# A change to a kernel

A Trainium2 kernel in raw Bass. Each change is traced through the code before it is run; then its result is given, and at the end why.

## The inputs

From the reference program:

~~~python
D_MODEL = 1024
BATCH = 1
SEQ = 512
DEPTH = 2
DEC_BATCH = 1
DEC_SEQ = 32
PAST_LEN = 128
CHUNK = 64
N_EVEN = (DEPTH + 1) // 2
N_ODD = DEPTH // 2
ALPHA = (2 * DEPTH) ** 0.25
BETA = (8 * DEPTH) ** -0.25
LN_EPS = 1e-5
D_MIX = D_MODEL
GLA_HEADS = 4
GLA_DV = D_MIX // 2 // GLA_HEADS
GLA_DK = GLA_DV // 2
GLA_GATE_RANK = 16
GLA_GATE_TAU = 16.0
POOL_GROUPS = 4
POOL_WIDTH = D_MIX // 2
POOL_CH = POOL_WIDTH // POOL_GROUPS
POOL_WINDOWS = (2, 4, 8, 16)
POOL_HIST = 15
D_IN_EVEN = 2 * GLA_HEADS * GLA_DK + 2 * GLA_HEADS * GLA_DV + GLA_GATE_RANK + POOL_WIDTH
MLA_HEADS = 8
MLA_NOPE = 64
MLA_ROPE = 32
MLA_V = 64
MLA_Q_RANK = 256
MLA_KV_RANK = 128
ROPE_THETA = 10000.0
ATTN_Q_BLOCK = 128
MLA_SCALE = (MLA_NOPE + MLA_ROPE) ** -0.5
GMLP_GROUPS = 4
GMLP_WIDTH = D_MIX - MLA_HEADS * MLA_V
GMLP_CH = GMLP_WIDTH // GMLP_GROUPS
GMLP_CHUNK = 128
D_IN_ODD = MLA_Q_RANK + MLA_KV_RANK + MLA_ROPE + 2 * GMLP_WIDTH
N_GROUPS = 4
EXPERTS_PER_GROUP = 8
TOP_K = 2
~~~

The reference program's inputs, by name, type and shape:

~~~text
x_prompt: float32 [1, 512, 1024]
x_sample: float32 [1, 32, 1024]
state_gla: float32 [1, 1, 4, 64, 128]
state_pool: float32 [1, 1, 15, 512]
cache_mla_ckv: float32 [1, 1, 128, 128]
cache_mla_kpe: float32 [1, 1, 128, 32]
w_in_even: float32 [1, 1024, 2064]
w_gate_up: float32 [1, 16, 256]
b_gate: float32 [1, 256]
gla_norm_g: float32 [1, 128]
pool_w: float32 [1, 4, 128, 128]
pool_scale: float32 [1, 512]
w_out_even: float32 [1, 1024, 1024]
w_in_odd: float32 [1, 1024, 1440]
mla_q_norm_g: float32 [1, 256]
mla_w_uq: float32 [1, 256, 768]
mla_kv_norm_g: float32 [1, 128]
mla_w_uk: float32 [1, 128, 512]
mla_w_uv: float32 [1, 128, 512]
gmlp_norm_g: float32 [1, 512]
gmlp_norm_b: float32 [1, 512]
gmlp_ws: float32 [1, 4, 128, 128]
gmlp_bs: float32 [1, 4, 128]
w_out_odd: float32 [1, 1024, 1024]
ln_mix_g: float32 [2, 1024]
ln_mix_b: float32 [2, 1024]
router_group_w: float32 [2, 1024, 4]
router_group_b: float32 [2, 4]
router_expert_w: float32 [2, 1024, 32]
router_expert_b: float32 [2, 32]
expert_w1: float32 [2, 32, 1024, 256]
expert_w3: float32 [2, 32, 1024, 256]
expert_w2: float32 [2, 32, 256, 1024]
ln_ffn_g: float32 [2, 1024]
ln_ffn_b: float32 [2, 1024]
~~~

## The kernel

This version passes the check below. Parts that the changes do not touch are left out, as marked.

~~~python
import concourse.bass as bass
from concourse import mybir
from contextlib import ExitStack
import numpy as np
F32 = mybir.dt.float32
I32 = mybir.dt.int32
U32 = mybir.dt.uint32
ALU = mybir.AluOpType
ACT = mybir.ActivationFunctionType
AX = mybir.AxisListType
P = 128
DM = 1024
KT = DM // P
SEQ, DEC, PAST = 512, 32, 128
TOK = SEQ + DEC
ROWS = [128, 128, 128, 128, 32]
NT = len(ROWS)
# ... lines 18 to 20 left out
NE, DE = 32, 256
NG, EPG = 4, 8
SLOTS = 64
OVER = 2 * TOK // SLOTS + 1
MAXB = NE + OVER
# ... lines 26 to 31 stand in the diff
AW, MW = QR + P + MR, 512
SCALE = float((MN + MR) ** -0.5)
GH, GK, GV, GR = 4, 64, 128, 16
def put(table, name, array):
    a = np.zeros((P, array.shape[1]), np.float32)
    a[:array.shape[0]] = array
    table[name] = a
def constant_table():
    c = {}
    i = np.arange(P)
    put(c, "ident", np.eye(P))
    put(c, "tri_strict", (i[:, None] < i[None, :]) * 1.0)
# ... lines 44 to 54 stand in the diff
    chunk = i // 64
    put(c, "gate_sum", ((i[:, None] <= i[None, :]) & (chunk[:, None] == chunk[None, :])) / 16.0)
# ... lines 57 to 61 left out
        before = (i[:, None] - P) > (i[None, :] - w)
# ... lines 63 to 66 left out
    pos = np.concatenate([np.arange(SEQ), PAST + np.arange(DEC)])
    pos = np.concatenate([pos, np.zeros(NT * P - TOK)]).astype(np.float32)
    ang = (pos[:, None] * inv[None, :]).astype(np.float32).reshape(NT, P, 16).transpose(1, 0, 2)
# ... lines 70 to 76 stand in the diff
    at, places = 0, {}
    for g in ("all", "route", "even", "rope"):
        first = at
# ... lines 80 to 84 left out
class Constants:
    def __init__(self, nc, ctx, S, group, name):
        first, width = S.places["group " + group]
        self.places, self.tile = S.places, ctx.enter_context(nc.sbuf_tensor(name, [P, width], F32))
        self.source = S.d["constants"][:, first:first + width]
# ... lines 90 to 92 left out
class Stage(ExitStack):
    def __init__(self, nc, prefix):
        super().__init__()
        self.nc, self.prefix, self.sems = nc, prefix, []
    def sb(self, name, shape, dt=F32):
        return self.enter_context(self.nc.sbuf_tensor(self.prefix + name, shape, dt))
    def sem(self, name):
        self.sems.append(self.nc.alloc_semaphore(self.prefix + "s_" + name))
        return self.sems[-1]
# ... lines 102 to 107 left out
class Chain:
    def __init__(self, sem):
        self.sem, self.n = sem, 0
    def inc(self, ins):
        ins.then_inc(self.sem, 1)
        self.n += 1
        return self.n
class Norm:
    def __init__(self, nc, sb, sem, name, ring=2, by_act=False):
        self.nc, self.ring = nc, ring
        self.by_act = by_act
        if by_act:
            self.neg, self.shift = sb(name + "_neg", [P, ring]), sb(name + "_shift", [P, ring])
            self.shifted, self.gained = sem(name + "_shifted"), sem(name + "_gained")
        self.g, self.b = sb(name + "_g", [P, DM]), sb(name + "_b", [P, DM])
        self.st, self.mv = sb(name + "_st", [P, ring, 12]), sb(name + "_mv", [P, ring, 2])
        self.ve, self.rstd = (sb(name + s, [P, ring]) for s in ("_ve", "_rstd"))
        self.var, self.root, self.centred, self.scaled, self.done = (sem(name + s) for s in ("_var", "_root", "_centred", "_scaled", "_done"))
        self.chain = Chain(sem(name + "_dve"))
    def link(self, dve, ins):
        dve.wait_ge(self.chain.sem, self.chain.inc(ins))
# ... lines 129 to 137 left out
        V, i = self.nc.vector, t % self.ring
# ... lines 139 to 147 left out
        V, i = self.nc.vector, t % self.ring
        V.scalar_tensor_tensor(src[0:n, :], src[0:n, :], self.mv[0:n, i, 0:1], self.g[0:n, :], ALU.subtract, ALU.mult).then_inc(self.centred, 1)
    def finish(self, dve, t, n, src, dst):
        V, i = self.nc.vector, t % self.ring
# ... lines 152 to 154 left out
    def scalar(self, act, t, n, src=None):
        A, i = self.nc.scalar, t % self.ring
# ... lines 157 to 177 left out
class Weights(Stage):
    W13, W2 = KT * 2 * DE, 2 * DM
    def __init__(self, nc, S, layer):
        super().__init__(nc, f"w{layer}_")
        self.S, self.layer, self.more = S, layer, None
        self.in13 = [self.sem(f"in13_{j}") for j in range(NBUF)]
        self.in2 = [self.sem(f"in2_{j}") for j in range(NBUF)]
    def place(self, m):
        return m % NBUF
    def turn(self, m):
        return m // NBUF + 1
# ... lines 189 to 195 left out
    def load13(self, sp, e, j):
        for i, name in enumerate(("expert_w1", "expert_w3")):
            sp.dma_start(self.w13(j)[:, i, :, :, :], self.S.d[name][self.layer, bass.ds(e, 1), :, :].rearrange("e (h p k) n -> p (e h) k n", h=2, k=4)).then_inc(self.in13[j], 16)
    def load2(self, sp, e, j):
        sp.dma_start(self.w2(j), self.S.d["expert_w2"][self.layer, bass.ds(e, 1), :, :].rearrange("e (p f) n -> p (e f) n", f=2)).then_inc(self.in2[j], 16)
    def load_first(self, sp, places):
# ... lines 202 to 207 stand in the diff
        for h, bank in enumerate((lower, upper)):
            for k in rows:
# ... lines 210 to 220 left out
        ins = V.scalar_tensor_tensor(s[0:n, cols], x_tok[0:n, t, cols], ALPHA, y, ALU.mult, ALU.add)
# ... lines 222 to 226 left out
    for _ in range(3):
# ... lines 228 to 231 left out
    def __init__(self, nc, sb, sem, name, ring):
        self.nc, self.ring = nc, ring
        self.g, self.b = sb(name + "_g", [P, DM]), sb(name + "_b", [P, DM])
        self.st, self.mv, self.rstd = sb(name + "_st", [P, ring, 12]), sb(name + "_mv", [P, ring, 2]), sb(name + "_rstd", [P, ring])
        self.half, self.tmp = sb(name + "_half", [P, ring]), sb(name + "_tmp", [P, ring])
        self.done = sem(name + "_done")
        self.chain = Chain(sem(name + "_dve"))
    def link(self, dve, ins):
        dve.wait_ge(self.chain.sem, self.chain.inc(ins))
    def statistics(self, dve, i, n, src):
        V, r = self.nc.vector, i % self.ring
# ... lines 243 to 248 left out
        V, r = self.nc.vector, i % self.ring
# ... lines 250 to 254 left out
        for h, bank in enumerate((lower, upper)):
# ... lines 256 to 262 left out
def even_mixer(nc, S, W):
    bank, x_tok, ident = S.bank, S.x_tok, S.ident("ident")
# ... lines 265 to 268 left out
    ORDER = [0, 4, 1, 2, 3]
    PLACE = [ORDER.index(t) for t in range(NT)]
# ... lines 271 to 276 stand in the diff
        w = [S.shared[:, c * KT * 512:(c + 1) * KT * 512].rearrange("p (k n) -> p k n", k=KT) for c in range(4)]
        wg = sb("wg", [P, KT, GR])
        wo = sb("wo", [P, KT, DM])
        xT = sb("xT", [P, KT, TOK])
# ... lines 281 to 303 left out
        rs, rh, rq = sb("rs", [P, GH]), sb("rh", [P, GH]), sb("rq", [P, GH])
# ... lines 305 to 308 left out
        ln = RowNorm(nc, sb, sem, "mix", 2)
# ... lines 310 to 312 left out
        w_in = [sem(f"w_in{c}") for c in range(4)]
        wo_in = sem("wo_in")
        p_xT, a_xT, p_g, a_g = sem("p_xT"), sem("a_xT"), sem("p_g"), sem("a_g")
        p_in, in_sb = sem("p_in"), sem("in_sb")
        p_z, a_gate, d_la, p_b, d_d, a_exp, d_q, p_s, d_s = (sem(x) for x in ("p_z", "a_gate", "d_la", "p_b", "d_d", "a_exp", "d_q", "p_s", "d_s"))
        p_k2, a_k2, p_mix, a_mix, p_pool, a_pool = (sem(x) for x in ("p_k2", "a_k2", "p_mix", "a_mix", "p_pool", "a_pool"))
        p_sps, p_oc, d_st, a_sq, a_er, d_o, p_c, a_c = (sem(x) for x in ("p_sps", "p_oc", "d_st", "a_sq", "a_er", "d_o", "p_c", "a_c"))
        p_y, d_y, d_zero, d_gn = sem("p_y"), sem("d_y"), sem("d_zero"), sem("d_gn")
        dch, ach = Chain(sem("d_chain")), Chain(sem("a_chain"))
        block = ctx.enter_context(nc.Block(no_gpsimd_drain=True))
        D = S.d
        @block.sync
        def _(sp):
            sp.dma_start(S.ident.tile[:], S.ident.source).then_inc(c_in, 16)
            sp.dma_start(x_tok[:, 0:2, :], D["x_prompt"][0, 0:256, :].rearrange("(t p) d -> p t d", p=P)).then_inc(x_in[0], 16)
            sp.dma_start(x_tok[:, 2:4, :], D["x_prompt"][0, 256:512, :].rearrange("(t p) d -> p t d", p=P)).then_inc(x_in[1], 16)
            sp.dma_start(x_tok[0:DEC, 4, :], D["x_sample"][0]).then_inc(x_in[2], 16)
            win = D["w_in_even"][0].rearrange("(k p) n -> p k n", p=P)
            sp.dma_start(wg[:], win[:, :, GCOL:GCOL + GR]).then_inc(g_in, 16)
            for c in range(4):
# ... lines 333 to 338 stand in the diff
                src = state_s if j == 1 else state
                for h in range(2):
                    sp.dma_start(dst[0, 0].rearrange("(m h) k v -> h k m v", h=2)[h], src[64 * h:64 * h + 64, :, h, :]).then_inc(S.out_done, 16)
            for j, t in enumerate(ORDER):
                sp.wait_ge(ln.done, j + 1)
# ... lines 344 to 347 left out
        def _(act):
# ... lines 349 to 399 left out
            for j, t in enumerate(ORDER):
# ... lines 401 to 433 left out
                ins.then_inc(a_sq, 1)
                if ahead:
# ... lines 436 to 441 stand in the diff
            def link(ins):
                dve.wait_ge(dch.sem, dch.inc(ins))
# ... lines 444 to 519 left out
        def _(pool):
            for j, dst in ((1, S.o["pool_state_sample"]), (4, S.o["pool_state_prompt"])):
                n = ROWS[ORDER[j]]
                pool.wait_ge(in_sb, 4 * j + 4)
                pool.dma_start(dst[0, 0], xp[n - 15:n, j % 4, :]).then_inc(S.out_pool, 16)
            pool.wait_ge(S.out_pool, 32)
        @block.tensor
        def _(pe):
# ... lines 528 to 611 left out
            for j, t in enumerate(ORDER):
# ... lines 613 to 676 left out
                pe.wait_ge(d_o, j + 1)
                pe.wait_ge(a_pool, j + 1)
                for m in range(4):
# ... lines 680 to 685 stand in the diff
    FIRST, FW = [0, AW, AW + MW], [AW, MW, MW]
    KPOS = [0, 128, 256, 384, SEQ + PAST]
    with Stage(nc, "m1_") as ctx:
        sb = ctx.sb
        qT = sb("qT", [P, MH, TOK])
        kT = sb("kT", [P, MH, KEYS])
        val = sb("val", [P, NT + 1, MH * MV])
# ... lines 693 to 740 left out
            dch, ach, gch = Chain(sem("d_chain")), Chain(sem("a_chain")), Chain(sem("g_chain"))
# ... lines 742 to 837 left out
                def link(ins):
                    dve.wait_ge(dch.sem, dch.inc(ins))
# ... lines 840 to 1001 left out
        with Stage(nc, "m1a_") as ac:
# ... lines 1003 to 1011 left out
            free = S.shared[:, 2 * (W.W13 + W.W2):]
            catP = free[:, 0:KT * P].rearrange("p (k n) -> p k n", k=KT)
            ln = RowNorm(nc, ab, sem, "mix", 2)
            wo_in, ln_in = sem("wo_in"), sem("ln_in")
# ... lines 1016 to 1021 stand in the diff
            N_ITEMS = len(items)
            block = ac.enter_context(nc.Block(no_gpsimd_drain=True))
            @block.sync
            def _(sp):
# ... lines 1026 to 1031 stand in the diff
                    sp.dma_start(S.x_rows.rearrange("(t h) c -> t (h c)", h=2)[t * P:t * P + n, :], x_tok[0:n, t, :]).then_inc(S.x_stored, 16)
            @block.tensor
            def _(pe):
# ... lines 1035 to 1041 left out
                def turn(i):
                    t, h = items[i]
                    n = ROWS[t]
                    pe.wait_ge(a_p, i + 1)
                    if i >= 2:
                        pe.wait_ge(d_pT, i - 1)
                    for b, (_, at, rows) in enumerate(KB[t]):
                        mm = T.transpose(bank[3 + i % 2][0:rows, b * P:b * P + n], pr[0:n, i % 3, b * P:b * P + rows], ident[0:n, 0:n])
                    mm.then_inc(p_pT, 1)
# ... lines 1051 to 1112 left out
                pe.wait_ge(a_u, NT)
                sample_products(range(4, 8))
# ... lines 1115 to 1120 stand in the diff
                def turned_u(t, source):
                    n = ROWS[t]
# ... lines 1123 to 1132 left out
                for i, (t, h) in enumerate(items):
# ... lines 1134 to 1140 left out
                        turned_u(t - 1, 6)
                    if t >= 1 and h == 3:
# ... lines 1143 to 1148 stand in the diff
                def link(ins):
                    dve.wait_ge(dch.sem, dch.inc(ins))
# ... lines 1151 to 1211 left out
            def _(pool):
                pool.wait_ge(ln.done, NT)
def moe(nc, S, W):
    bank, x_tok, ident, gates = S.bank, S.x_tok, S.ident("ident"), S.gates
    layer, place, turn = W.layer, W.place, W.turn
    LAST = [place(PEELED), place(PEELED + 1)]
    L = f"l{layer}_"
    with Stage(nc, L) as ctx:
        sb = ctx.sb
        W.more = sb("more", [P, (NBUF - 2) * (W.W13 + W.W2)])
# ... lines 1222 to 1234 stand in the diff
            gi = rb("r_gi", [P, NT, 8], U32)
            gsel = rb("r_gsel", [P, NT])
            pen = rb("r_pen", [P, NT, NG])
            em = rb("r_em", [P, NT, NE])
# ... lines 1239 to 1243 left out
            dv = rb("r_dv", [P, NT])
            ed = rb("r_ed", [P, NT])
# ... lines 1246 to 1263 stand in the diff
            nblk = rb("r_nblk", [NE, 1])
            nblkb = rb("r_nblkb", [NE, P])
            bend = rb("r_bend", [NE, 1])
            cmpb = rb("r_cmpb", [NE, OVER])
            base = rb("r_base", [P, NE])
# ... lines 1269 to 1423 stand in the diff
                link(V.tensor_scalar(tmp1[:, 0:OVER // 2], C("pairs")[0:1, :], nb1[:], None, ALU.is_lt))
                link(V.reduce_sum(nb1[:], tmp1[:, 0:OVER // 2], AX.X))
                V.tensor_scalar(meta[:, MAXB:MAXB + 1], nb1[:], 2.0, float(NE - 4), ALU.mult, ALU.add)
# ... lines 1427 to 1445 stand in the diff
            sil = eb("e_sil", [SLOTS, 2, DE])
# ... lines 1447 to 1459 stand in the diff
                for m in range(NBUF, PEELED + 2):
                    j = place(m)
# ... lines 1462 to 1472 left out
                        W.load2(sp, e, LAST[j])
            @block.gpsimd
# ... lines 1475 to 1483 stand in the diff
                    pool.wait_ge(xT_ps, m + 1)
                    nc.gpsimd.tensor_copy(gcur[:, j:j + 1], gidx[:, bass.ds(m, 1)]).then_inc(g_cp, 1)
                    pool.wait_ge(g_cp, m + 1)
                    pool.sem_inc(going, 1)
# ... lines 1488 to 1645 left out
def combine(nc, S, layer, turned=None):
    bank, x_tok, ident, gates = S.bank, S.x_tok, S.ident("ident"), S.gates
    with Stage(nc, f"c{layer}_") as cc:
        cb, cs = cc.sb, cc.sem
        yin = cb("y", [P, 3, 2, DM])
        s = cb("s", [P, NT, DM])
        ln = Norm(nc, cb, cs, "ffn", ring=NT, by_act=True)
        y_in = [cs(f"y_in{j}") for j in range(3)]
        ln_w, summed, first, p_xT, a_xT = cs("ln_w"), cs("summed"), cs("first"), cs("p_xT"), cs("a_xT")
        block = cc.enter_context(nc.Block(no_gpsimd_drain=True))
# ... lines 1656 to 1674 left out
            def turn(t):
                n = ROWS[t]
                for h in range(2):
                    act.wait_ge(p_xT, 2 * t + h + 1)
                    A.activation(turned[0][:, 4 * h:4 * h + 4, t * P:t * P + n],
                                 bank[(2 * t + h) % 4][:].rearrange("p (k n) -> p k n", k=4)[:, :, 0:n], ACT.Copy).then_inc(a_xT, 1)
# ... lines 1681 to 1689 left out
        def _(dve):
            V = nc.vector
            for t, n in enumerate(ROWS):
                src = s[0:n, t, :]
# ... lines 1694 to 1700 stand in the diff
                ln.vector(dve, t, n, s[:, t, :], x_tok[:, t, :])
        @block.gpsimd
        def _(pool):
            pool.wait_ge(ln_w, 32)
            for t, n in enumerate(ROWS):
                ln.pool(pool, t, n, s[:, t, :], x_tok[:, t, :])
            pool.wait_ge(ln.done, NT)
# ... lines 1708 to 1722 left out
        S = State()
        S.d, S.o, S.places = d, o, places
        S.x_tok = ctx.enter_context(nc.sbuf_tensor("x_tok", [P, NT, DM], F32))
        S.ident = Constants(nc, ctx, S, "all", "ident")
        S.bank = [ctx.enter_context(nc.psum_tensor(f"bank{i}", [P, 512], F32)) for i in range(8)]
        S.shared = ctx.enter_context(nc.sbuf_tensor("shared", [P, max(4 * KT * 512, 2 * (Weights.W13 + Weights.W2) + KT * TOK)], F32))
        S.gates = ctx.enter_context(nc.sbuf_tensor("gates", [P, NT, 2], F32))
        S.out_done = ctx.enter_context(nc.semaphore("out_done"))
        S.x_stored = ctx.enter_context(nc.semaphore("x_stored"))
        S.out_pool = ctx.enter_context(nc.semaphore("out_pool"))
        S.x_rows = nc.dram_tensor("x_rows", [2 * TOK, HALF], F32, kind="Internal").ap()
        S.y_rows = nc.dram_tensor("y_rows", [4 * TOK, HALF], F32, kind="Internal").ap()
        S.y_pairs = S.y_rows.rearrange("(t k h) c -> t k (h c)", k=2, h=2)
        S.OUT_ODD = 16 * (4 + 2 * NT + 1)
# ... lines 1737 to 1745 left out
            def _(sp):
                sp.wait_ge(S.out_done, S.OUT_ODD + 16 * NT)
                sp.wait_ge(S.out_pool, 32)
# ... lines 1749 to 1776 left out
~~~

## The check

Each version is built for the chip and then run in the instruction-level simulator with its race detector on. The run must end, and the outputs must be finite and agree with the reference within bounds. A version can fail by a data race, a semaphore race, a deadlock, NaN or inf, wrong values, a read of memory that it has not written, or a refusal by the build. The simulator fills memory that was never written with NaN and refuses most reads of bytes that still belong to an earlier tile. The race detector takes semaphore waits and drains, with what follows from them, as order. Queue order serves between TensorE's matmuls and transposes, except in the row-tile case below; on another engine it does not order a compute instruction's write after an earlier compute instruction's read, whatever the distance. It also counts as data races, when nothing orders them, two engines on one PSUM bank and 32-partition quadrant, reads included; two matmuls from different row tiles of one tiling mode into one bank and quadrant; and two Pool instructions in which different Q7 cores both read or both write the same 16 partitions, the cores being counted from each operand's start partition. A wait on an engine's compute instruction covers its earlier compute instructions. Most reads of SBUF or PSUM bytes last written under another tensor's name are refused, padding included.

## Change 1, to the kernel above

~~~diff
--- before.py
+++ after.py
@@ -26,6 +26,8 @@
 NBUF = 6
 PEELED = 28
 BIG = 1e30
+ABSENT = 131072.0
+ORDERS = [[4, 0, 1, 2, 3], [0, 1, 2, 3, 4]]
 HALF = DM // 2
 MH, MN, MR, MV = 8, 64, 32, 64
 QW, QR = MN + MR, 256
@@ -44,11 +46,11 @@
     put(c, "tri_incl", (i[:, None] <= i[None, :]) * 1.0)
     put(c, "ones", np.ones((P, P)))
     put(c, "iota", np.tile(np.arange(P)[None, :], (P, 1)))
-    put(c, "iota_slot", np.tile((np.arange(P) % SLOTS)[None, :], (P, 1)))
     tok = np.arange(NT)[None, :] * P + i[:, None]
     valid = tok < TOK
     put(c, "valid", valid * 1.0)
-    put(c, "assignment", ((2 * tok[:, :, None] + np.arange(2) + 1) * valid[:, :, None]).reshape(P, 2 * NT))
+    for layer, order in enumerate(ORDERS):
+        put(c, f"assignment{layer}", (4 * tok[:, order, None] + 2 * np.arange(2) - ABSENT).reshape(P, 2 * NT))
     put(c, "fills", np.tile(np.arange(9)[None, :] * SLOTS, (P, 1)))
     put(c, "pairs", np.tile(np.arange(OVER // 2)[None, :] * 2.0, (P, 1)))
     put(c, "half", (i[:, None] >= SLOTS) * 1.0)
@@ -70,7 +72,7 @@
     put(c, "upto", (i[:, None] <= i[None, :]) * 1.0)
     put(c, "cos", np.cos(ang).reshape(P, NT * 16))
     put(c, "sin", np.sin(ang).reshape(P, NT * 16))
-    groups = {"all": ["ident"], "route": ["tri_strict", "tri_incl", "ones", "iota", "iota_slot", "valid", "assignment", "fills", "pairs", "half"],
+    groups = {"all": ["ident"], "route": ["tri_strict", "tri_incl", "ones", "iota", "valid", "assignment0", "assignment1", "fills", "pairs", "half"],
               "rope": ["cos", "sin", "upto"]}
     groups["even"] = [n for n in c if all(n not in g for g in groups.values())]
     c = {n: c[n] for g in ("all", "route", "even", "rope") for n in groups[g]}
@@ -202,6 +204,48 @@
         for m in places:
             self.load13(sp, m, m)
             self.load2(sp, m, m)
+class Logits:
+    FIRST = 2 * (Weights.W13 + Weights.W2)
+    def __init__(self, nc, S, W, order, banks):
+        self.nc, self.S, self.W, self.order, self.banks = nc, S, W, order, banks
+        part = S.shared[:, self.FIRST:]
+        self.ring = part[:, 0:2 * KT * P].rearrange("p (i k n) -> p i k n", i=2, k=KT)
+        self.wr = part[:, 2 * KT * P:2 * KT * P + KT * (NG + NE)].rearrange("p (k n) -> p k n", k=KT)
+        self.loaded, self.turned, self.copied, self.ready = (W.sem("logits_" + x) for x in ("loaded", "turned", "copied", "ready"))
+    def load(self, sp):
+        layer = self.W.layer
+        sp.dma_start(self.wr[:, :, 0:NG], self.S.d["router_group_w"][layer].rearrange("(k p) n -> p k n", p=P)).then_inc(self.loaded, 16)
+        sp.dma_start(self.wr[:, :, NG:], self.S.d["router_expert_w"][layer].rearrange("(k p) n -> p k n", p=P)).then_inc(self.loaded, 16)
+    def turn(self, pe, i):
+        t = self.order[i]
+        n = ROWS[t]
+        for h in range(2):
+            m = 2 * i + h
+            if m >= 4:
+                pe.wait_ge(self.copied, m - 3)
+            for q in range(4):
+                k = 4 * h + q
+                mm = self.nc.tensor.transpose(self.S.bank[self.banks[m % 4]][:, q * P:q * P + n], self.S.x_tok[0:n, t, k * P:(k + 1) * P], self.S.ident("ident")[0:n, 0:n])
+            mm.then_inc(self.turned, 1)
+    def copy(self, act, i):
+        n = ROWS[self.order[i]]
+        for h in range(2):
+            m = 2 * i + h
+            act.wait_ge(self.turned, m + 1)
+            if i >= 2 and h == 0:
+                act.wait_ge(self.ready, i - 1)
+            self.nc.scalar.activation(self.ring[:, i % 2, 4 * h:4 * h + 4, 0:n], self.S.bank[self.banks[m % 4]][:].rearrange("p (k n) -> p k n", k=4)[:, :, 0:n],
+                                      ACT.Copy).then_inc(self.copied, 1)
+    def place(self, i, n):
+        return self.S.bank[7 if i < NT - 1 else 6][0:n, i * 36:(i + 1) * 36]
+    def product(self, pe, i):
+        n = ROWS[self.order[i]]
+        if i == 0:
+            pe.wait_ge(self.loaded, 32)
+        pe.wait_ge(self.copied, 2 * i + 2)
+        for k in range(KT):
+            mm = self.nc.tensor.matmul(self.place(i, n), self.ring[:, i % 2, k, 0:n], self.wr[:, k, :], start=(k == 0), stop=(k == KT - 1))
+        mm.then_inc(self.ready, 1)
 def out_products(T, lower, upper, t, catT, wo, rows):
     n = ROWS[t]
     if t < 4:
@@ -271,6 +315,7 @@
     NCH = [1 if t == 4 else 2 for t in ORDER]
     CDONE = [sum(NCH[:j]) for j in range(NT + 1)]
     OUT_BANKS = [(2, 3), (0, 1), (2, 3), (0, 1), (2, 3)]
+    R = W.logits = Logits(nc, S, W, ORDERS[0], [0, 1, 4, 5])
     with Stage(nc, "m0_") as ctx:
         sb, sem = ctx.sb, ctx.sem
         C = Constants(nc, ctx, S, "even", "m0_const")
@@ -333,6 +378,7 @@
                 sp.dma_start(w[c], win[:, :, COLS[c]:COLS[c] + 512]).then_inc(w_in[c], 16)
             sp.dma_start(wo[:], D["w_out_even"][0].rearrange("(k p) n -> p k n", p=P)).then_inc(wo_in, 16)
             sp.wait_ge(p_in, 4 * NT)
+            R.load(sp)
             W.load_first(sp, range(2))
             for j, dst in ((1, S.o["gla_state_sample"]), (4, S.o["gla_state_prompt"])):
                 sp.wait_ge(d_st, CDONE[j + 1])
@@ -436,6 +482,8 @@
                     evacuate(ahead, 3)
                 act.wait_ge(p_c, j + 1)
                 A.activation(cat(j)[:, 0:4, :], bank[6][:].rearrange("p (g n) -> p g n", g=4)[:, :, 0:n], ACT.Copy, scale=gn[:, 0:1]).then_inc(a_c, 1)
+            for i in range(NT - 1):
+                R.copy(act, i)
         @block.vector
         def _(dve):
             V = nc.vector
@@ -680,6 +728,15 @@
                     mm = T.transpose(bank[6][:, m * P:m * P + n], co[0:n, m * P:(m + 1) * P], ident[0:n, 0:n])
                 mm.then_inc(p_c, 1)
             out_heads(4)
+            pe.wait_ge(d_y, 4)
+            pe.wait_ge(d_st, CDONE[NT])
+            pe.wait_ge(d_o, NT)
+            for i in range(NT):
+                if i < NT - 1:
+                    pe.wait_ge(ln.done, PLACE[R.order[i]] + 1)
+                    R.turn(pe, i)
+                if i > 0:
+                    R.product(pe, i - 1)
 def odd_mixer(nc, S, W):
     bank, x_tok, ident, D = S.bank, S.x_tok, S.ident("ident"), S.d
     KEYS = SEQ + PAST + DEC
@@ -1016,6 +1073,7 @@
             p_s, d_nb, a_p, p_pT, d_pT, p_o, d_att, p_u, a_u, p_att, a_att, p_y, d_y = (
                 sem(x) for x in ("p_s", "d_nb", "a_p", "p_pT", "d_pT", "p_o", "d_att", "p_u", "a_u", "p_att", "a_att", "p_y", "d_y"))
             dch = Chain(sem("d_chain"))
+            R = W.logits = Logits(nc, S, W, ORDERS[1], [3, 4, 5, 6])
             items = [(t, h) for t in range(NT) for h in range(MH)]
             KB = [[(k, k * P, P) for k in range(t + 1)] for t in range(4)] + [[(4, SEQ, PAST), (5, SEQ + PAST, DEC)]]
             WIDTH = [sum(r for _, _, r in b) for b in KB]
@@ -1026,6 +1084,7 @@
                 sp.dma_start(wo[:], D["w_out_odd"][0].rearrange("(k p) n -> p k n", p=P)).then_inc(wo_in, 16)
                 sp.dma_start(ln.g[:], D["ln_mix_g"][1:2, :].to_broadcast([P, DM])).then_inc(ln_in, 16)
                 sp.dma_start(ln.b[:], D["ln_mix_b"][1:2, :].to_broadcast([P, DM])).then_inc(ln_in, 16)
+                R.load(sp)
                 W.load_first(sp, range(2))
                 for t, n in enumerate(ROWS):
                     sp.wait_ge(ln.done, t + 1)
@@ -1115,6 +1174,14 @@
                 turn_att(LAST, 1)
                 pe.wait_ge(a_att, NT)
                 sample_products(range(0, 4)).then_inc(p_y, 1)
+                pe.wait_ge(d_pT, N_ITEMS)
+                pe.wait_ge(d_y, 4)
+                for i in range(NT):
+                    if i < NT - 1:
+                        pe.wait_ge(ln.done, i + 1)
+                        R.turn(pe, i)
+                    if i > 0:
+                        R.product(pe, i - 1)
             @block.scalar
             def _(act):
                 A = nc.scalar
@@ -1143,6 +1210,8 @@
                         turned_att(t - 1, 7)
                 turned_u(NT - 1, 0)
                 turned_att(NT - 1, 1)
+                for i in range(NT - 1):
+                    R.copy(act, i)
             @block.vector
             def _(dve):
                 V = nc.vector
@@ -1222,13 +1291,14 @@
         meta = sb("meta", [1, 64], I32)
         gidx = sb("gidx", [P, MAXB + 2], I32)
         sidx = sb("sidx", [P, MAXB + 2], I32)
+        xg = sb("e_xg", [P, 2, HALF])
+        gcur = sb("e_gcur", [P, 2], I32)
         with Stage(nc, L) as rc:
             rb, rs = rc.sb, rc.sem
             C = Constants(nc, rc, S, "route", L + "const")
-            xT = S.shared[:, 2 * (W.W13 + W.W2):2 * (W.W13 + W.W2) + KT * TOK].rearrange("p (k n) -> p k n", k=KT)
-            wr = rb("r_w", [P, KT, NG + NE])
+            R = W.logits
+            SAMPLE, FINAL = R.order.index(4), NT - 1
             bias = rb("r_b", [P, NG + NE])
-            lT = rb("r_lT", [NG + NE, TOK])
             lg = rb("r_lg", [P, NT, NG + NE])
             g8 = rb("r_g8", [P, NT, 8])
             gm = rb("r_gm", [P, NT, 8])
@@ -1246,18 +1316,12 @@
             rden = rb("r_rden", [P, NT])
             oh = rb("r_oh", [P, NT, 2, NE])
             A = rb("r_A", [P, NT, NE])
-            pre = rb("r_pre", [P, NT + 1, NE])
-            rank = rb("r_rank", [P, NT * NE], I32)
-            fl = rb("r_fl", [P, NT * NE], I32)
-            po = rb("r_po", [P, NT * NE], I32)
-            blk = rb("r_blk", [P, NT, NE])
-            pos = rb("r_pos", [P, NT, NE])
             prod = rb("r_prod", [P, NT, 2, NE])
-            later = prod[:, :, 0, :]
-            bsel = rb("r_bsel", [P, 2 * NT])
+            rank, blk, later, bsel = (rb("r_" + x, [P, 2 * NT]) for x in ("rank", "blk", "later", "bsel"))
+            ranki, fl, po = (rb("r_" + x, [P, 2 * NT], I32) for x in ("ranki", "fl", "po"))
             psel = rb("r_psel", [P, 2 * NT])
-            free = xT.rearrange("p k n -> p (k n)")
-            widths = [2 * NT * P, 2 * NT * MAXB, 2 * NT * MAXB]
+            free = S.shared[:, R.FIRST:]
+            widths = [2 * NT * SLOTS, 2 * NT * MAXB, 2 * NT * MAXB]
             ohp, ohb, val = (free[:, sum(widths[:i]):sum(widths[:i + 1])].rearrange("p (i n) -> p i n", i=2 * NT) for i in range(3))
             cnt = rb("r_cnt", [NE, 1])
             cmp9 = rb("r_cmp9", [NE, 9])
@@ -1269,155 +1333,155 @@
             row = rb("r_row", [1, 64])
             tmp1 = rb("r_tmp1", [1, 64])
             nb1 = rb("r_nb1", [1, 1])
-            vf = rb("r_vf", [P, MAXB])
-            pad = rb("r_pad", [P, MAXB])
-            vi = rb("r_vi", [P, MAXB], I32)
-            gf = rb("r_gf", [P, MAXB])
-            w_in, p_tr, a_xT = rs("w_in"), rs("p_tr"), rs("a_xT")
-            p_log, d_lT, p_lg, d_ready, p_ready = rs("p_log"), rs("d_lT"), rs("p_lg"), rs("d_ready"), rs("p_ready")
-            a_ready, dch = rs("a_ready"), Chain(rs("d_chain"))
+            tok2 = rb("r_tok2", [P, MAXB], I32)
+            w_in = rs("w_in")
+            d_top, p_count, d_blocks, p_base, d_over, p_over, d_place, p_place, a_ready, a_exp = (
+                rs(x) for x in ("d_top", "p_count", "d_blocks", "p_base", "d_over", "p_over", "d_place", "p_place", "a_ready", "a_exp"))
+            xg_zero = rs("xg_zero")
+            dch = Chain(rs("d_chain"))
             block = rc.enter_context(nc.Block(no_gpsimd_drain=True))
             @block.sync
             def _(sp):
-                sp.dma_start(C.tile[:], C.source).then_inc(w_in, 16)
-                sp.dma_start(wr[:, :, 0:NG], S.d["router_group_w"][layer].rearrange("(k p) n -> p k n", p=P)).then_inc(w_in, 16)
-                sp.dma_start(wr[:, :, NG:], S.d["router_expert_w"][layer].rearrange("(k p) n -> p k n", p=P)).then_inc(w_in, 16)
                 sp.dma_start(bias[:, 0:NG], S.d["router_group_b"][layer:layer + 1, :].to_broadcast([P, NG])).then_inc(w_in, 16)
                 sp.dma_start(bias[:, NG:], S.d["router_expert_b"][layer:layer + 1, :].to_broadcast([P, NE])).then_inc(w_in, 16)
+                sp.dma_start(C.tile[:], C.source).then_inc(w_in, 16)
                 W.load_first(sp, range(2, NBUF))
+            @block.gpsimd
+            def _(pool):
+                nc.gpsimd.memset(xg[:], 0.0).then_inc(xg_zero, 1)
+                nc.gpsimd.memset(gcur[:], 0).then_inc(xg_zero, 1)
+                pool.wait_ge(xg_zero, 2)
             @block.tensor
             def _(pe):
-                for t, n in enumerate(ROWS):
-                    for h in range(2):
-                        i = 2 * t + h
-                        if i >= 4:
-                            pe.wait_ge(a_xT, i - 3)
-                        for q in range(4):
-                            k = 4 * h + q
-                            mm = nc.tensor.transpose(bank[i % 4][:, q * P:q * P + n], x_tok[0:n, t, k * P:(k + 1) * P], ident[0:n, 0:n])
-                        mm.then_inc(p_tr, 1)
-                pe.wait_ge(a_xT, 2 * NT)
-                pe.wait_ge(w_in, 80)
-                for h in range(2):
-                    for k in range(KT):
-                        mm = nc.tensor.matmul(bank[4 + h][0:NG + NE, 0:TOK // 2], wr[:, k, :], xT[:, k, h * (TOK // 2):(h + 1) * (TOK // 2)],
-                                              start=(k == 0), stop=(k == KT - 1))
-                    mm.then_inc(p_log, 1)
-                pe.wait_ge(d_lT, 2)
-                for t, n in enumerate(ROWS):
-                    mm = nc.tensor.transpose(bank[6][0:n, t * 36:(t + 1) * 36], lT[:, t * P:t * P + n], ident[0:36, 0:36])
-                mm.then_inc(p_lg, 1)
-                pe.wait_ge(d_ready, 1)
-                nc.tensor.matmul(bank[0][:, 0:NT * NE], C("tri_strict"), A[:].rearrange("p t e -> p (t e)"), start=True, stop=False)
-                mm = nc.tensor.matmul(bank[0][:, 0:NT * NE], C("ones"), pre[:, 0:NT, :].rearrange("p t e -> p (t e)"), start=False, stop=True)
-                mm = nc.tensor.matmul(bank[1][0:NE, 0:1], pre[:, NT, :], C("ones")[:, 0:1], start=True, stop=True)
-                mm.then_inc(p_ready, 1)
-                pe.wait_ge(d_ready, 2)
-                nc.tensor.matmul(bank[2][:, 0:NE], nblkb[:], C("tri_strict")[0:NE, 0:NE], start=True, stop=True)
-                nc.tensor.matmul(bank[3][0:NE, 0:1], C("tri_incl")[0:NE, 0:NE], nblk[:], start=True, stop=True).then_inc(p_ready, 1)
-                pe.wait_ge(d_ready, 3)
-                nc.tensor.matmul(bank[4][0:1, 0:OVER], C("ones")[0:NE, 0:1], cmpb[:], start=True, stop=True).then_inc(p_ready, 1)
-                pe.wait_ge(d_ready, 4)
-                for i in range(2 * NT):
-                    mm = nc.tensor.matmul(bank[5][:, 0:MAXB], ohp[:, i, :], val[:, i, :], start=(i == 0), stop=(i == 2 * NT - 1))
-                mm.then_inc(p_ready, 1)
+                T = nc.tensor
+                R.turn(pe, FINAL)
+                R.product(pe, FINAL)
+                pe.wait_ge(w_in, 48)
+                pe.wait_ge(d_top, 1)
+                for i in range(FINAL):
+                    T.matmul(bank[1][0:NE, 0:1], A[:, i, :], C("ones")[:, 0:1], start=(i == 0), stop=False)
+                T.matmul(bank[0][:, 0:FINAL * NE], C("tri_strict"), A[:, 0:FINAL, :].rearrange("p t e -> p (t e)"), start=True, stop=False, skip_group_check=True)
+                for i in range(FINAL):
+                    T.matmul(bank[0][:, (i + 1) * NE:NT * NE].rearrange("p (t e) -> p t e", e=NE), C("ones"),
+                             A[:, i:i + 1, :].to_broadcast([P, NT - 1 - i, NE]), start=False, stop=False, skip_group_check=True)
+                pe.wait_ge(d_top, 2)
+                T.matmul(bank[1][0:NE, 0:1], A[:, FINAL, :], C("ones")[:, 0:1], start=False, stop=True).then_inc(p_count, 1)
+                T.matmul(bank[0][:, FINAL * NE:NT * NE], C("tri_strict"), A[:, FINAL, :], start=False, stop=True, skip_group_check=True).then_inc(p_count, 1)
+                pe.wait_ge(d_blocks, 1)
+                T.matmul(bank[2][:, 0:NE], nblkb[:], C("tri_strict")[0:NE, 0:NE], start=True, stop=True).then_inc(p_base, 1)
+                T.matmul(bank[3][0:NE, 0:1], C("tri_incl")[0:NE, 0:NE], nblk[:], start=True, stop=True).then_inc(p_base, 1)
+                for half in range(2):
+                    pe.wait_ge(d_place, half + 1)
+                    for i in range(NT * half, NT * (half + 1)):
+                        mm = T.matmul(bank[5][0:SLOTS, 0:MAXB], ohp[:, i, :], val[:, i, :], start=(i == 0), stop=(i == 2 * NT - 1))
+                mm.then_inc(p_place, 1)
+                pe.wait_ge(d_over, 1)
+                T.matmul(bank[4][0:1, 0:OVER], C("ones")[0:NE, 0:1], cmpb[:], start=True, stop=True).then_inc(p_over, 1)
             @block.scalar
             def _(act):
-                for i in range(2 * NT):
-                    t, h = i // 2, i % 2
-                    n = ROWS[t]
-                    act.wait_ge(p_tr, i + 1)
-                    nc.scalar.activation(xT[:, 4 * h:4 * h + 4, t * P:t * P + n],
-                                         bank[i % 4][:].rearrange("p (k n) -> p k n", k=4)[:, :, 0:n], ACT.Copy).then_inc(a_xT, 1)
-                act.wait_ge(a_ready, 1)
-                nc.scalar.activation(ge[:], ge[:], ACT.Exp).then_inc(p_lg, 1)
-                nc.scalar.activation(ed[:], dv[:], ACT.Exp).then_inc(p_lg, 1)
+                R.copy(act, FINAL)
+                for s in (slice(0, FINAL), slice(FINAL, NT)):
+                    act.wait_ge(a_ready, 1 if s.start == 0 else 2)
+                    nc.scalar.activation(ge[:, s, :], ge[:, s, :], ACT.Exp).then_inc(a_exp, 1)
+                    nc.scalar.activation(ed[:, s], dv[:, s], ACT.Exp).then_inc(a_exp, 1)
             @block.vector
             def _(dve):
                 V = nc.vector
                 def link(ins):
                     dve.wait_ge(dch.sem, dch.inc(ins))
-                for h in range(2):
-                    dve.wait_ge(p_log, h + 1)
-                    V.tensor_copy(lT[:, h * (TOK // 2):(h + 1) * (TOK // 2)], bank[4 + h][0:36, 0:TOK // 2]).then_inc(d_lT, 1)
                 link(V.memset(g8[:], -BIG))
                 link(V.memset(lg[:], 0.0))
-                dve.wait_ge(p_lg, 1)
-                dve.wait_ge(w_in, 80)
-                V.tensor_tensor(lg[:, 0:4, :], bank[6][:, 0:144].rearrange("p (t n) -> p t n", t=4),
-                                bias[:].unsqueeze(1).to_broadcast([P, 4, 36]), ALU.add)
-                link(V.tensor_tensor(lg[0:DEC, 4, :], bank[6][0:DEC, 144:180], bias[0:DEC, :], ALU.add))
-                link(V.tensor_copy(g8[:, :, 0:NG], lg[:, :, 0:NG]))
-                for t in range(NT):
-                    ins = V.max(gm[:, t, :], g8[:, t, :])
+                dve.wait_ge(w_in, 48)
+                def choose(first, last):
+                    s, c = slice(first, last), last - first
+                    dve.wait_ge(R.ready, last)
+                    if first <= SAMPLE < last:
+                        ins = V.tensor_tensor(lg[0:DEC, SAMPLE, :], R.place(SAMPLE, DEC), bias[0:DEC, :], ALU.add)
+                    full = [i for i in range(first, last) if i != SAMPLE]
+                    if full:
+                        a, b = full[0], full[-1] + 1
+                        ins = V.tensor_tensor(lg[:, a:b, :], bank[7 if b < NT else 6][:, a * 36:b * 36].rearrange("p (t n) -> p t n", n=36),
+                                              bias[:].unsqueeze(1).to_broadcast([P, b - a, 36]), ALU.add)
+                    link(ins)
+                    link(V.tensor_copy(g8[:, s, 0:NG], lg[:, s, 0:NG]))
+                    for i in range(first, last):
+                        ins = V.max(gm[:, i, :], g8[:, i, :])
+                    link(ins)
+                    for i in range(first, last):
+                        ins = V.max_index(gi[:, i, :], gm[:, i, :], g8[:, i, :])
+                    link(ins)
+                    link(V.tensor_copy(gsel[:, s], gi[:, s, 0]))
+                    link(V.tensor_tensor(pen[:, s, :], C("iota")[:, 0:NG].unsqueeze(1).to_broadcast([P, c, NG]),
+                                         gsel[:, s].unsqueeze(2).to_broadcast([P, c, NG]), ALU.not_equal))
+                    for i in range(first, last):
+                        ins = V.scalar_tensor_tensor(em[:, i, :].rearrange("p (g e) -> p g e", g=NG), pen[:, i, :].unsqueeze(2).to_broadcast([P, NG, EPG]),
+                                                     -BIG, lg[:, i, NG:].rearrange("p (g e) -> p g e", g=NG), ALU.mult, ALU.add)
+                    link(ins)
+                    for i in range(first, last):
+                        ins = V.max(ev[:, i, :], em[:, i, :])
+                    link(ins)
+                    for i in range(first, last):
+                        ins = V.max_index(ei[:, i, :], ev[:, i, :], em[:, i, :])
+                    link(ins)
+                    link(V.tensor_copy(esel[:, s, :], ei[:, s, 0:2]))
+                    for k in range(2):
+                        ins = V.tensor_tensor(oh[:, s, k, :], C("iota")[:, 0:NE].unsqueeze(1).to_broadcast([P, c, NE]),
+                                              esel[:, s, k:k + 1].to_broadcast([P, c, NE]), ALU.is_equal)
+                    link(ins)
+                    if first <= SAMPLE < last:
+                        link(V.tensor_scalar(oh[:, SAMPLE, :, :], oh[:, SAMPLE, :, :], C("valid")[:, 4:5], None, ALU.mult))
+                    link(V.tensor_tensor(A[:, s, :], oh[:, s, 0, :], oh[:, s, 1, :], ALU.add))
+                    dve.sem_inc(d_top, 1)
+                    V.tensor_tensor(ge[:, s, :], g8[:, s, 0:NG], gm[:, s, 0:1].to_broadcast([P, c, NG]), ALU.subtract)
+                    V.tensor_tensor(dv[:, s], ev[:, s, 1], ev[:, s, 0], ALU.subtract).then_inc(a_ready, 1)
+                choose(0, FINAL)
+                choose(FINAL, NT)
+                dve.wait_ge(p_count, 1)
+                link(V.tensor_copy(cnt[:], bank[1][0:NE, 0:1]))
+                link(V.tensor_scalar(cmp9[:], C("fills")[0:NE, :], cnt[:], None, ALU.is_lt))
+                link(V.reduce_sum(nblk[:], cmp9[:, 1:9], AX.X))
+                V.tensor_copy(nblkb[:], nblk[:].to_broadcast([NE, P])).then_inc(d_blocks, 1)
+                dve.wait_ge(p_count, 2)
+                for k in range(2):
+                    ins = V.tensor_tensor(prod[:, :, k, :], oh[:, :, k, :], bank[0][:, 0:NT * NE].rearrange("p (t e) -> p t e", e=NE), ALU.mult)
                 link(ins)
-                for t in range(NT):
-                    ins = V.max_index(gi[:, t, :], gm[:, t, :], g8[:, t, :])
-                link(ins)
-                link(V.tensor_copy(gsel[:], gi[:, :, 0]))
-                link(V.tensor_tensor(pen[:], C("iota")[:, 0:NG].unsqueeze(1).to_broadcast([P, NT, NG]),
-                                     gsel[:].unsqueeze(2).to_broadcast([P, NT, NG]), ALU.is_equal))
-                link(V.tensor_scalar(pen[:], pen[:], BIG, -BIG, ALU.mult, ALU.add))
-                for t in range(NT):
-                    ins = V.tensor_tensor(em[:, t, :].rearrange("p (g e) -> p g e", g=NG), lg[:, t, NG:].rearrange("p (g e) -> p g e", g=NG),
-                                          pen[:, t, :].unsqueeze(2).to_broadcast([P, NG, EPG]), ALU.add)
-                link(ins)
-                for t in range(NT):
-                    ins = V.max(ev[:, t, :], em[:, t, :])
-                link(ins)
-                for t in range(NT):
-                    ins = V.max_index(ei[:, t, :], ev[:, t, :], em[:, t, :])
-                link(ins)
-                V.tensor_tensor(ge[:], g8[:, :, 0:NG], gm[:, :, 0:1].to_broadcast([P, NT, NG]), ALU.subtract)
-                link(V.tensor_tensor(dv[:], ev[:, :, 1], ev[:, :, 0], ALU.subtract))
-                link(V.tensor_copy(esel[:], ei[:, :, 0:2]))
-                dve.sem_inc(a_ready, 1)
-                for k in range(2):
-                    ins = V.tensor_tensor(oh[:, :, k, :], C("iota")[:, 0:NE].unsqueeze(1).to_broadcast([P, NT, NE]),
-                                          esel[:, :, k:k + 1].to_broadcast([P, NT, NE]), ALU.is_equal)
-                link(ins)
-                for k in range(2):
-                    ins = V.tensor_tensor(oh[:, :, k, :], oh[:, :, k, :], C("valid").unsqueeze(2).to_broadcast([P, NT, NE]), ALU.mult)
-                link(ins)
-                link(V.tensor_tensor(A[:], oh[:, :, 0, :], oh[:, :, 1, :], ALU.add))
-                link(V.memset(pre[:, 0, :], 0.0))
-                for t in range(NT):
-                    link(V.tensor_tensor(pre[:, t + 1, :], pre[:, t, :], A[:, t, :], ALU.add))
-                dve.sem_inc(d_ready, 1)
-                dve.wait_ge(p_lg, 3)
+                link(V.reduce_sum(rank[:].rearrange("p (t k) -> p t k", k=2), prod[:], AX.X))
+                link(V.tensor_copy(ranki[:], rank[:]))
+                V.tensor_scalar(fl[:], ranki[:], 6, None, ALU.arith_shift_right)
+                link(V.tensor_scalar(po[:], ranki[:], SLOTS - 1, None, ALU.bitwise_and))
+                V.tensor_copy(blk[:], fl[:])
+                link(V.tensor_copy(psel[:], po[:]))
+                V.tensor_tensor(ohp, C("iota")[:, 0:SLOTS].unsqueeze(1).to_broadcast([P, 2 * NT, SLOTS]),
+                                psel[:].unsqueeze(2).to_broadcast([P, 2 * NT, SLOTS]), ALU.is_equal)
+                dve.wait_ge(p_base, 1)
+                link(V.scalar_tensor_tensor(base[:], C("iota")[:, 0:NE], -1.0, bank[2][:, 0:NE], ALU.mult, ALU.add))
+                link(V.tensor_tensor(prod[:].rearrange("p t k e -> p (t k) e"), oh[:].rearrange("p t k e -> p (t k) e"),
+                                     base[:].unsqueeze(1).to_broadcast([P, 2 * NT, NE]), ALU.mult))
+                link(V.reduce_sum(later[:].rearrange("p (t k) -> p t k", k=2), prod[:], AX.X))
+                link(V.scalar_tensor_tensor(later[:], blk[:], float(NE - 1), later[:], ALU.add, ALU.add))
+                link(V.scalar_tensor_tensor(later[:], blk[:], 1.0, later[:], ALU.is_ge, ALU.mult))
+                link(V.tensor_tensor(bsel[:], later[:], esel[:].rearrange("p t k -> p (t k)"), ALU.add))
+                for half in range(2):
+                    s = slice(NT * half, NT * (half + 1))
+                    link(V.tensor_tensor(ohb[:, s, :], C("iota")[:, 0:MAXB].unsqueeze(1).to_broadcast([P, NT, MAXB]),
+                                         bsel[:, s].unsqueeze(2).to_broadcast([P, NT, MAXB]), ALU.is_equal))
+                    V.tensor_tensor(val[:, s, :], ohb[:, s, :], C(f"assignment{layer}")[:, s].unsqueeze(2).to_broadcast([P, NT, MAXB]), ALU.mult).then_inc(d_place, 1)
+                dve.wait_ge(p_base, 2)
+                link(V.tensor_copy(bend[:], bank[3][0:NE, 0:1]))
+                V.tensor_scalar(cmpb[:], C("iota")[0:NE, 0:OVER], bend[:], None, ALU.is_ge).then_inc(d_over, 1)
+                dve.wait_ge(a_exp, 4)
                 V.tensor_scalar(rden[:], ed[:], 1.0, None, ALU.add)
                 link(V.reduce_sum(gp[:], ge[:], AX.X))
                 link(V.tensor_tensor(rden[:], rden[:], gp[:], ALU.mult))
                 link(V.reciprocal(gates[:, :, 0], rden[:]))
                 link(V.tensor_tensor(gates[:, :, 1], gates[:, :, 0], ed[:], ALU.mult))
-                dve.wait_ge(p_ready, 1)
-                link(V.tensor_copy(cnt[:], bank[1][0:NE, 0:1]))
-                link(V.tensor_scalar(cmp9[:], C("fills")[0:NE, :], cnt[:], None, ALU.is_lt))
-                link(V.reduce_sum(nblk[:], cmp9[:, 1:9], AX.X))
-                V.tensor_copy(nblkb[:], nblk[:].to_broadcast([NE, P])).then_inc(d_ready, 1)
-                link(V.tensor_copy(rank[:], bank[0][:, 0:NT * NE]))
-                V.tensor_scalar(fl[:], rank[:], 6, None, ALU.arith_shift_right)
-                link(V.tensor_scalar(po[:], rank[:], SLOTS - 1, None, ALU.bitwise_and))
-                dve.wait_ge(p_ready, 2)
-                link(V.tensor_copy(bend[:], bank[3][0:NE, 0:1]))
-                V.tensor_scalar(cmpb[:], C("iota")[0:NE, 0:OVER], bend[:], None, ALU.is_ge).then_inc(d_ready, 1)
-                V.tensor_copy(pos[:].rearrange("p t e -> p (t e)"), po[:])
-                link(V.tensor_copy(blk[:].rearrange("p t e -> p (t e)"), fl[:]))
-                link(V.scalar_tensor_tensor(base[:], C("iota")[:, 0:NE], -1.0, bank[2][:, 0:NE], ALU.mult, ALU.add))
-                link(V.scalar_tensor_tensor(later, blk[:], float(NE - 1), base[:].unsqueeze(1).to_broadcast([P, NT, NE]), ALU.add, ALU.add))
-                link(V.scalar_tensor_tensor(blk[:], blk[:], 1.0, later, ALU.is_ge, ALU.mult))
-                link(V.tensor_tensor(blk[:], blk[:], C("iota")[:, 0:NE].unsqueeze(1).to_broadcast([P, NT, NE]), ALU.add))
-                for src, dst in ((blk, bsel), (pos, psel)):
-                    for k in range(2):
-                        ins = V.tensor_tensor(prod[:, :, k, :], oh[:, :, k, :], src[:], ALU.mult)
-                    link(ins)
-                    link(V.reduce_sum(dst[:].rearrange("p (t k) -> p t k", k=2), prod[:], AX.X))
-                V.tensor_tensor(ohp, C("iota_slot").unsqueeze(1).to_broadcast([P, 2 * NT, P]),
-                                psel[:].unsqueeze(2).to_broadcast([P, 2 * NT, P]), ALU.is_equal)
-                link(V.tensor_tensor(ohb, C("iota")[:, 0:MAXB].unsqueeze(1).to_broadcast([P, 2 * NT, MAXB]),
-                                     bsel[:].unsqueeze(2).to_broadcast([P, 2 * NT, MAXB]), ALU.is_equal))
-                V.tensor_tensor(val, ohb, C("assignment").unsqueeze(2).to_broadcast([P, 2 * NT, MAXB]), ALU.mult).then_inc(d_ready, 1)
-                dve.wait_ge(p_ready, 3)
+                dve.wait_ge(p_place, 1)
+                for h in range(2):
+                    ins = V.tensor_scalar(sidx[SLOTS * h:SLOTS * (h + 1), 0:MAXB], bank[5][0:SLOTS, 0:MAXB], ABSENT + h, None, ALU.add)
+                link(ins)
+                link(V.tensor_scalar(tok2[:], sidx[:, 0:MAXB], 2, 1, ALU.arith_shift_right, ALU.logical_shift_left))
+                link(V.tensor_scalar(gidx[:, 0:MAXB], tok2[:], C("half"), None, ALU.add))
+                dve.wait_ge(p_over, 1)
                 link(V.tensor_copy(row[:, 0:OVER], bank[4][0:1, 0:OVER]))
                 link(V.tensor_scalar(tmp1[:, 0:OVER], row[:, 0:OVER], float(NE), None, ALU.is_lt))
                 link(V.reduce_sum(nb1[:], tmp1[:, 0:OVER], AX.X))
@@ -1427,19 +1491,8 @@
                 V.tensor_scalar(meta[:, MAXB + 1:MAXB + 2], nb1[:], 2.0, float(NE - 2 - PEELED), ALU.mult, ALU.add)
                 V.tensor_copy(meta[:, 0:NE], C("iota")[0:1, 0:NE])
                 link(V.tensor_scalar(meta[:, NE:MAXB], row[:, 0:OVER], float(NE - 1), None, ALU.min))
-                dve.wait_ge(p_ready, 4)
-                V.tensor_scalar(vf[:], bank[5][:, 0:MAXB], -1.0, None, ALU.add)
-                link(V.tensor_scalar(pad[:], bank[5][:, 0:MAXB], 0.5, 131072.0, ALU.is_lt, ALU.mult))
-                link(V.tensor_tensor(vf[:], vf[:], pad[:], ALU.add))
-                link(V.tensor_copy(vi[:], vf[:]))
-                link(V.tensor_scalar(vi[:], vi[:], -2, None, ALU.bitwise_and))
-                link(V.tensor_copy(gf[:], vi[:]))
-                V.tensor_scalar(gidx[:, 0:MAXB], gf[:], C("half"), None, ALU.add)
-                link(V.tensor_scalar(vf[:], vf[:], 2.0, None, ALU.mult))
-                link(V.tensor_scalar(sidx[:, 0:MAXB], vf[:], C("half"), None, ALU.add))
         with Stage(nc, L) as ec:
             eb, es = ec.sb, ec.sem
-            xg = eb("e_xg", [P, 2, HALF])
             xTs = eb("e_xT", [P, 2, 4, P])
             up = eb("e_up", [SLOTS, 2, 512])
             hsum = eb("e_hsum", [SLOTS, 2, 512])
@@ -1447,13 +1500,12 @@
             hid = eb("e_hid", [SLOTS, 2, DE])
             hidT = eb("e_hidT", [P, 2, 2, SLOTS])
             ysb = eb("e_y", [P, 2, HALF])
-            gcur = eb("e_gcur", [P, 2], I32)
             scur = eb("e_scur", [P, 2], I32)
             xg_in = [es(f"xg_in{j}") for j in range(2)]
             y_out = [es(f"y_out{j}") for j in range(2)]
             xT_ps, xT_sb, h_ps, h_up, h_sum = es("xT_ps"), es("xT_sb"), es("h_ps"), es("h_up"), es("h_sum")
             h_sil, hid_sb, hT_ps, hT_sb, y_ps, y_sb = es("h_sil"), es("hid_sb"), es("hT_ps"), es("hT_sb"), es("y_ps"), es("y_sb")
-            xg_zero, going, g_cp, s_cp = es("xg_zero"), es("going"), es("g_cp"), es("s_cp")
+            going, g_cp, s_cp = es("going"), es("g_cp"), es("s_cp")
             block = ec.enter_context(nc.Block(no_gpsimd_drain=True))
             @block.sync
             def _(sp):
@@ -1475,9 +1527,7 @@
             def _(pool):
                 tail = pool.value_load(meta[0:1, MAXB:MAXB + 1], min_val=NE - 4, max_val=MAXB - 4)
                 pool.wait_ge(S.x_stored, 16 * NT * (layer + 1))
-                nc.gpsimd.memset(xg[:], 0.0).then_inc(xg_zero, 1)
-                pool.wait_ge(xg_zero, 1)
-                nc.gpsimd.memset(gcur[:], 0).then_inc(xT_ps, 2)
+                pool.sem_inc(xT_ps, 2)
                 gather_bound, scatter_bound = pool.to_reg(2 * TOK - 1), pool.to_reg(4 * TOK - 1)
                 def gather(b, j):
                     m = b + j
@@ -1694,7 +1744,7 @@
                 dve.wait_ge(y_in[t % 3], 16 * (t // 3 + 1))
                 dve.wait_ge(first, t + 1)
                 for k in range(2):
-                    ln.link(dve, V.scalar_tensor_tensor(src, yin[0:n, t % 3, k, :], gates[0:n, t, k:k + 1], src, ALU.mult, ALU.add))
+                    ln.link(dve, V.scalar_tensor_tensor(src, yin[0:n, t % 3, k, :], gates[0:n, ORDERS[layer].index(t), k:k + 1], src, ALU.mult, ALU.add))
                 dve.sem_inc(summed, 1)
                 if t == 0:
                     dve.wait_ge(ln_w, 32)
~~~

### Trace

1. The diff, in order.
- Constants: `ABSENT`, `ORDERS`; `iota_slot` goes; `assignment` becomes `assignment0/1` in router order, with no `valid` factor.
- `Logits`: a ring of two transposed tiles and `wr` in `S.shared` from `FIRST`; four semaphores on `W`; logits in banks 7 and 6.
- Even mixer: banks 0, 1, 4, 5; load, copies, turns and products for four tiles.
- Odd mixer: the same with banks 3 to 6.
- `moe`: `xg` and `gcur` move up a stage; routing is redone with `choose`, `d_top`, `p_count`, `d_blocks`, `p_base`, `d_place`, `p_place`, `d_over`, `p_over`, `a_exp`; new `rank`, `blk`, `later`, `bsel`, `psel`.
- Experts: `pool.sem_inc(xT_ps, 2)` replaces the increment on the memset. `combine`: gates are read through `ORDERS[layer].index(t)`.

2. Does the ring land on live data? W13 = 4096 and W2 = 2048, so FIRST = 12288. The ring is 12288..14336 and `wr` 14336..14624, inside 16640. In the even mixer this is `w[3]`; `R.load(sp)` follows `sp.wait_ge(p_in, 4 * NT)`. In the odd mixer ring slot 0 is exactly `catP`; a copy into it waits for `turned`, which PE raises after its `sample_products`. Closed for the printed readers; other users of `free` are left out.

3. Can the ring deadlock? PE runs turn 0, turn 1, product 0, turn 2, product 1, turn 3, product 2, product 3. Turn 2 wants `copied` 1 and 2; product 0 has already had `copied` 2. Copy 2 wants `ready` 1, from product 0. Copy 3 wants `ready` 2, from product 1, ahead of turn 3. In `moe`, turn 4 (m = 8, 9) wants `copied` 5 and 6; the mixer leaves 8. Copy 4 wants `ready` 3; it is 4. Product 4 wants `copied` 10. It runs.

4. Are the logits read in the right place? Layer 0 has SAMPLE = 0: `choose(0, 4)` takes bank 7 columns 0:36 for 32 rows, then 36:144 for positions 1 to 3; `choose(4, 5)` takes bank 6, 144:180. Layer 1 has SAMPLE = 4, bank 6, and `full` is empty. `dve.wait_ge(R.ready, last)` orders each read. While DVE reads bank 7, PE and ACT use banks 0, 1, 6 or 3, 4, 6. Closed.

5. Do the counts survive split accumulation? `start=True` on bank 0 columns 0:128 clears the bits of the whole bank, as the Trainium skill's PSUM page states for a first matmul. The i = 0 ones-product spans 32:160: it adds on 32:128 and overwrites 128:160. Trip i = 3 covers 128:160. The last strict-triangle product adds there. Bank 1 is a separate group in a separate bank. The FINAL transposes in banks 0 and 1 were evacuated before, by product 4's wait on `copied` 10. Counts and ranks are right, with `A` masked by `C("valid")[:, 4:5]`.

6. Are `ohp`, `ohb`, `val` safe over the ring? OVER = 18 and MAXB = 50, so widths are 640 + 500 + 500 = 1640, inside the ring. Their first write follows `p_count` 2, which PE raises after product 4. `w_in` 48 is three DMAs. `a_exp` reaches 4. Closed.

7. Who removes the 96 empty rows of the sample tile from the placement, now that `assignment` has lost `valid`? For p = 32..127 `lg` keeps its memset 0. `g8` holds four zeros, so the group is 0; `em` is 0 for experts 0..7 and -BIG elsewhere. `esel` is therefore an expert of group 0 in each column: 0 and 1 if ties are listed in turn. The mask touches `oh` only, not `esel`.

8. Following such a row: `prod = oh * bank[0]` is 0, so `rank` = 0, `blk` = 0 and `psel` = 0. The `blk >= 1` test makes `later` 0. Then `V.tensor_tensor(bsel[:], later[:], esel...)` gives `bsel` = `esel`, a real first block. The old code formed `bsel` from masked `oh` too, giving 0, and multiplied by an assignment of 0 for such a row. Now `val` is `ohb` times `4 * tok + 2 * k - ABSENT`, which is nonzero.

9. Does the matmul leave those partitions out? `ohp[:, i, :]` and `val[:, i, :]` contract over all 128 partitions, and `ohp` for these rows is 1 at slot 0. So 96 bogus values are summed into slot 0 of the block `esel` names. For k = 0: 96 × (-131072) + 4 × (544 + ... + 639) = -12582912 + 227136 = -12355776. The k = 1 column adds 192 more than that in its block.

10. Can the final arithmetic absorb it? `ABSENT + h` cancels one -131072, that of the real assignment in the slot. For expert 0 `sidx` becomes about -12355776 + 4·tok, and `gidx` about -6177888 + 2·tok. A block of expert 0 without any real assignment would also be negative. No line clamps either index. The printed bounds, `2 * TOK - 1` and `4 * TOK - 1`, are upper bounds; absent slots are meant to be 131072 and 65536. Thus the first assignment of each affected expert loses its gather row and its scatter row. The fault occurs in both layers and does not depend on timing.

11. What does a negative index do? The gather and scatter calls are among the lines left out, and the Trainium skill does not say how a negative index meets the bound. If it counts as out of range, the row is skipped: the two `y_rows` halves for that token and k are never written in layer 0, and `combine` adds `yin` for every token and k. Unwritten memory is NaN. If the comparison is signed, the address lies far outside the tensor instead.

12. Remaining places. `bank[5][0:64]` into `sidx[64:128]` is one PSUM input with an allowed output start. For valid rows `sidx` = 4·tok + 2k + h, and shifting by 2 then back by 1 gives 2·tok, plus `half`. In `combine`, sample tile 4 of layer 0 reads gate position 0, where `choose` put it. `xg` and `gcur` are zeroed under the same names, with `pool.wait_ge(xg_zero, 2)` before the expert stage.

13. Weighing: steps 2 to 6 and 12 show orderings that hold as far as printed. Steps 7 to 10 give a certain data fault: padded sample rows enter slot 0 of real blocks and make indices hugely negative. The likeliest visible result is dropped rows of `y_rows`, read as NaN by the layer 0 combine; an out-of-bounds gather is the close alternative, and finite wrong values the third. The forecast is failure by NaN.

Verdict before the run: it produces NaN or inf (chance of passing: 6 in 100).

### Result

The version produced NaN or inf.

~~~text
NonfiniteError: y_rows has 2048 nan elements, 3.125%
~~~

## Trying a fix

Steps 7 to 11 found it. 65536 is the sample tile's 32 rows of 2048 values; the 2048 NaN elements are four `y_rows` rows of 512, likely two halves of two slot-0 assignments. Restoring `valid` in `assignment` zeroes the empty rows at their source, for both layers.

~~~diff
--- before.py
+++ after.py
@@ -51,5 +51,5 @@
     put(c, "valid", valid * 1.0)
     for layer, order in enumerate(ORDERS):
-        put(c, f"assignment{layer}", (4 * tok[:, order, None] + 2 * np.arange(2) - ABSENT).reshape(P, 2 * NT))
+        put(c, f"assignment{layer}", ((4 * tok[:, order, None] + 2 * np.arange(2) - ABSENT) * valid[:, order, None]).reshape(P, 2 * NT))
     put(c, "fills", np.tile(np.arange(9)[None, :] * SLOTS, (P, 1)))
     put(c, "pairs", np.tile(np.arange(OVER // 2)[None, :] * 2.0, (P, 1)))
~~~

Empty sample rows now add zero to bank 5, so a filled slot holds one assignment minus 131072 and an unfilled slot holds 0. Filled indices are exact again, and absent ones lie above both bounds. The table keeps its shape, so no space or semaphore count moves. The remaining risk is a race or wrong value in layer 1 or the odd mixer, which the NaN may have hidden; a pass is likely. Chance of passing: 88 in 100.

The patched version passed the check.

The pass confirms that the padded rows were the source of the NaN and that it hid no second fault the check can find; the patched version was not run on a chip. The patch cures the fault, adds no order and gives up only the unmasked table. A mask on `val` or `ohp` at the `SAMPLE` columns would also serve. The first try's likely two halves of two assignments rest on left-out scatter lines. Its 65536 is 2048 / 0.03125, the size of the read that the message implies, and not the absent gather index; that this read is the sample tile's is inferred from the size, since the load in `combine` is left out.

## Why change 1 failed

The deciding rule comes from the code: every partition of `ohp` and `val` enters the contraction, so a padded row must carry 0. Before the change the factor `valid` in `assignment` gave it that 0, whatever block and slot the row named. The corrupt indices are plain arithmetic, so a chip would compute them too, and likely lose the same rows (not run).

The trace in hindsight. Steps 7 to 9 decided it, and they hold: the unmasked `esel`, then the padded rows summed into slot 0. Recounted, -12355776, the further 192 and the `gidx` offset -6177888 are right. Step 11 rested on left-out gather and scatter calls and left two outcomes open, and step 13 added finite wrong values as a third; the result settles for NaN. The message names neither the layer nor the reader; the sample read in layer 0's `combine` is likely. The trace named no second fault, and the patched version showed none.

To carry over. When a change folds an absence offset into a one-hot placement table, check that padded rows still contribute zero to the matmul, because a mask applied to the one-hot does not reach indices taken from the unmasked selection.
